# A change to a kernel

A Trainium2 kernel in raw Bass. Each change is traced through the code before it is run; then its result is given, and at the end why.

## The inputs

From the reference program:

~~~python
D_MODEL = 1024
BATCH = 1
SEQ = 512
DEPTH = 2
HEAD_DIM = 64
GROUP_HEADS = 4
GROUP_WIDTH = GROUP_HEADS * HEAD_DIM
N_MIXERS = 4
MIX_WIDTH = N_MIXERS * GROUP_WIDTH
DIFF_HALF = HEAD_DIM // 2
MLSTM_CHUNK = 64
MLSTM_CONV = 4
HGRN_KEY = 64
HGRN_CHUNK = 16
NSA_KV_DIM = HEAD_DIM
CMP_LEN = 32
CMP_STRIDE = 16
SEL_BLOCK = 64
SEL_TOPK = 16
WINDOW = 512
Q_BLOCK = 128
N_GROUPS = 4
EXPERTS_PER_GROUP = 8
TOPK_IN_GROUP = 2
D_EXPERT = 256
EPS = 1e-6
NEG_INF = -1e30
LB_FLOOR = 1e-30
F32 = jnp.float32
IN_WIDTHS = (
    GROUP_WIDTH, GROUP_WIDTH, GROUP_WIDTH,
    GROUP_WIDTH, GROUP_WIDTH, GROUP_WIDTH, GROUP_HEADS, GROUP_HEADS, GROUP_WIDTH,
    GROUP_HEADS * HGRN_KEY, GROUP_HEADS * HGRN_KEY, GROUP_WIDTH, GROUP_WIDTH,
    GROUP_WIDTH, 6 * NSA_KV_DIM, 3 * GROUP_HEADS,
)
IN_COLS = sum(IN_WIDTHS)
kernel_name = "hymba_style_diffattn_mlstm_hgrn2_nsa_hmoe"
~~~

The reference program's inputs, by name, type and shape:

~~~text
x: float32 [1, 512, 1024]
norm_mix: float32 [2, 1024]
norm_ffn: float32 [2, 1024]
w_in: float32 [2, 1024, 3476]
w_out: float32 [2, 1024, 1024]
diff_q_gain: float32 [2, 32]
diff_k_gain: float32 [2, 32]
diff_lambda: float32 [2, 4, 32]
diff_sub_gain: float32 [2, 4, 64]
mlstm_conv: float32 [2, 4, 512]
mlstm_gate_bias: float32 [2, 2, 4]
mlstm_out_gain: float32 [2, 4, 64]
hgrn_lower_bounds: float32 [2, 256]
hgrn_out_gain: float32 [2, 4, 64]
nsa_cmp_pos: float32 [2, 2, 32, 64]
nsa_cmp_w1: float32 [2, 2, 2048, 64]
nsa_cmp_w2: float32 [2, 2, 64, 64]
nsa_q_gain: float32 [2, 64]
nsa_k_gain: float32 [2, 3, 64]
nsa_out_gain: float32 [2, 4, 64]
moe_w_group: float32 [2, 1024, 4]
moe_b_group: float32 [2, 4]
moe_w_expert: float32 [2, 1024, 32]
moe_b_expert: float32 [2, 32]
moe_w_gate: float32 [2, 4, 8, 1024, 256]
moe_w_up: float32 [2, 4, 8, 1024, 256]
moe_w_down: float32 [2, 4, 8, 256, 1024]
~~~

## The kernel

This version passes the check below. Parts that the changes do not touch are left out, as marked.

~~~python
import math
from contextlib import ExitStack
import numpy as np
import concourse.bass as bass
from concourse import mybir
F32 = mybir.dt.float32
I32 = mybir.dt.int32
ALU = mybir.AluOpType
ACT = mybir.ActivationFunctionType
AX = mybir.AxisListType
LAYERS, SEQ, DIM = 2, 512, 1024
P = 128
NC = SEQ // P
KD = DIM // P
HEADS, HD = 4, 64
GW = HEADS * HD
HALF = HD // 2
IN_COLS = 3476
EPS = 1e-6
NEG = -1e30
CMP_LEN, CMP_STRIDE = 32, 16
NCMP = (SEQ - CMP_LEN) // CMP_STRIDE + 1
EXPERTS, GROUPS, PER_GROUP, FF = 32, 4, 8, 256
HB = 32
NB = SEQ // HB
LEVELS = 5
LN_SPLIT = 2.0 ** 50
AQ, AK, AV, BV, BI, BF, BO, CI, CG, DQ, KS, VS, KW, VW, DG, PW = (
    0, 256, 512, 768, 1024, 1028, 1032, 1288, 1544, 1800, 2056, 2120, 2184, 2248, 2312, 2324)
W_IN = [(0, 512), (2824, 384), (3208, 268), (512, 256), (768, 512), (1800, 512), (1280, 260), (1540, 260),
        (2312, 512)]
PROJ = [
# ... lines 33 to 42 left out
LOADS = len(W_IN) + 2
R_DQ, R_DK, R_NQ, R_NK, R_OG, R_BG, R_BE, R_LAM, RW = 0, 32, 64, 128, 320, 1344, 1348, 1380, 1508
C_NM, C_NF, C_CONV, C_POS, C_LB, C_GB, CW = 0, 8, 16, 32, 64, 68, 70
K_ID, K_LVL, K_CAUS, K_CMPB, K_CMPV, K_SEG, K_IOTA, KW_ALL = (
    0, 128, 896, 1024, 1520, 1644, 2156, 2164)
MAPS = []
# ... lines 49 to 54 left out
ITERS = [(m, c) for m in range(len(MAPS)) for c in range(NC)]
ST = 1200
MOE_UNROLL = 2
MOE_TILES = 12 * MOE_UNROLL
MOE_TURNS = EXPERTS // MOE_UNROLL
WOFF = [0, 512, 896, 1152]
ROOTS = 5
# ... lines 62 to 71 left out
def psum_plan():
    at, n = {}, 0
    def add(key):
        nonlocal n
        at[key] = n
        n += 1
    for l in range(LAYERS):
# ... lines 79 to 100 left out
        for kind, i in attention_order():
# ... lines 102 to 129 left out
        at[(l, "moe")] = n
        n += MOE_TILES * MOE_TURNS
    return at
class Steps:
    def __init__(self, eng, own):
        self.eng, self.own, self.n = eng, own, {}
    def count(self, ins, sem):
        ins.then_inc(sem, 1)
        self.n[id(sem)] = self.n.get(id(sem), 0) + 1
        return self.n[id(sem)]
    def then(self, ins, sem=None):
        sem = self.own if sem is None else sem
        self.eng.wait_ge(sem, self.count(ins, sem))
def build(nc, d, out):
    ctx = ExitStack()
    with ctx:
        def sb(name, shape, dt=F32):
            return ctx.enter_context(nc.sbuf_tensor(name, shape, dt))
        def sem(name):
            return ctx.enter_context(nc.semaphore(name))
        X = sb("X", [P, NC, DIM])
        hT = sb("hT", [P, KD, SEQ])
        K = sb("K", [P, KW_ALL])
        R = sb("R", [P, RW])
        C = sb("C", [P, CW])
        M = sb("area", [P, 39008])
        st = sb("stats", [P, ST])
        def area(a, shape):
            n = int(np.prod(shape))
            v = M[:, a:a + n]
            if len(shape) == 2:
                v = v.rearrange("p (a b) -> p a b", a=shape[0])
            if len(shape) == 3:
                v = v.rearrange("p (a b c) -> p a b c", a=shape[0], b=shape[1])
            return v
        tok = area(0, [NC, DIM])
        Pn = area(4096, [NC, PW])
        wring = area(13392, [2, KD, 512])
        bias = area(21584, [8, 512])
        QKT = area(25680, [8, SEQ])
# ... lines 170 to 181 left out
        WT = area(25680, [2, 1280])
        D = area(28240, [2, SEQ])
        E = area(35932, [2, SEQ])
# ... lines 185 to 191 left out
        A = area(31836, [HEADS, SEQ])
        St = area(21584, [2, 16, P])
        ering = area(0, [2, 6144])
        h2n = area(24576, [NC, DIM])
        actT = area(28672, [2, 2, SEQ])
        sil = area(30720, [2, SEQ])
        wr = area(31744, [KD, 36])
        rt = area(32100, [NC, 36])
        ident = K[:, K_ID:K_ID + P]
        caus = K[:, K_CAUS:K_CAUS + P]
        psum = [ctx.enter_context(nc.psum_tensor(f"bank{i}", [P, 512], F32)) for i in range(8)]
        at = psum_plan()
        at_st = [0]
        def small(*shape):
            n = int(np.prod(shape))
            v = st[:, at_st[0]:at_st[0] + n]
            at_st[0] += n
            if len(shape) == 2:
                v = v.rearrange("p (a b) -> p a b", a=shape[0])
            if len(shape) == 3:
                v = v.rearrange("p (a b c) -> p a b c", a=shape[0], b=shape[1])
            return v
# ... lines 214 to 223 left out
        rbest, rsecond, rmark, gprob, rx1 = (small(NC) for _ in range(5))
        ghot, rx0 = small(NC, GROUPS), small(NC, GROUPS)
        hot1, hot2, l8 = (small(NC, PER_GROUP) for _ in range(3))
        rx = (rx0, rx1)
        gate = small(NC, GROUPS, PER_GROUP)
        assert at_st[0] <= ST
        names = """h2_ready const_in x_in par_in w1_in bias_in wr_in out_done
# ... lines 231 to 234 left out
        full = [sem(f"bank_full{i}") for i in range(8)]
        free = [sem(f"bank_free{i}") for i in range(8)]
        w_in_sem = [sem(f"w_in{i}") for i in range(2)]
        e_in = [sem(f"expert_in{i}") for i in range(MOE_UNROLL)]
        def take(eng, key):
            n = at[key]
            if n >= 8:
                eng.wait_ge(free[n % 8], n // 8)
            return psum[n % 8]
        def filled(ins, key):
            ins.then_inc(full[at[key] % 8], 1)
        def ready(eng, key):
            n = at[key]
            eng.wait_ge(full[n % 8], n // 8 + 1)
            return psum[n % 8]
        def release(ins, key):
            ins.then_inc(free[at[key] % 8], 1)
        def copied(eng, key):
            n = at[key]
            eng.wait_ge(free[n % 8], n // 8 + 1)
        def experts_done(eng, l):
            n = at[(l, "moe")] + MOE_TILES - 1
            eng.wait_ge(free[n % 8], n // 8 + 1 + MOE_TILES // 8 * (MOE_TURNS - 1))
        def x_ready(eng, l):
            if l:
                experts_done(eng, l - 1)
            else:
                eng.wait_ge(s["x_in"], 16)
        PTILES = []
        for g, parts in enumerate(PROJ):
            for kind, a, n, what in parts:
                for c in range(NC if kind == "n" else 1):
                    PTILES.append((g, kind, a, n, what, c, what == "kv" or len(PTILES) % 2 == 1))
        def ptile(l, g, kind, what, c):
            return (l, "pn", g, c) if kind == "n" else (l, "pt", what)
        LAST_OF = {g: ptile(0, *[(t[0], t[1], t[4], t[5]) for t in PTILES if t[0] == g][-1])[1:]
# ... lines 271 to 275 left out
        block = ctx.enter_context(nc.Block())
        @block.sync
        def _(sp):
            sp.dma_start(X[:, :, :], d["x"].rearrange("(c p) n -> p c n", p=P)).then_inc(s["x_in"], 16)
            sp.dma_start(K[:, :], d["constants"]).then_inc(s["const_in"], 16)
            def load_expert(l, e, u):
                for n, name in enumerate(("moe_w_gate", "moe_w_up")):
                    sp.dma_start(ering[:, u, 2048 * n:2048 * n + 2048].rearrange("p (k f) -> p k f", k=KD),
                                 d[name][l, bass.ds(e, 1)].rearrange("e (k p) f -> p (e k) f", p=P)) \
                        .then_inc(e_in[u], 16)
                sp.dma_start(ering[:, u, 4096:6144].rearrange("p (k f) -> p k f", k=2),
                             d["moe_w_down"][l, bass.ds(e, 1)].rearrange("e (k p) f -> p (e k) f", p=P)) \
                    .then_inc(e_in[u], 16)
            for l in range(LAYERS):
                if l:
                    experts_done(sp, l - 1)
                sp.dma_start(R[:, :], d["rows"][l:l + 1, :].to_broadcast([P, RW])).then_inc(s["par_in"], 16)
                sp.dma_start(C[:, :], d["columns"][l]).then_inc(s["par_in"], 16)
                for n in range(LOADS):
                    j = l * LOADS + n
                    if n >= 2:
                        ready(sp, (l,) + LAST_OF[n - 2])
                    if n < len(W_IN):
                        a, w = W_IN[n]
                        src = d["w_in"][l, :, a:a + w].rearrange("(k p) n -> p k n", p=P)
                    else:
                        w = 512
                        a = 512 * (n - len(W_IN))
                        src = d["w_out"][l, :, a:a + w].rearrange("(k p) n -> p k n", p=P)
                    sp.dma_start(wring[:, j % 2, :, 0:w], src).then_inc(w_in_sem[j % 2], 16)
                    if n == 1:
                        for i in range(2):
                            sp.dma_start(w1[:, i], d["nsa_cmp_w1"][l, i].rearrange("(j p) m -> p j m", p=P)) \
                                .then_inc(s["w1_in"], 16)
                        sp.dma_start(w2[0:HD, :, :], d["nsa_cmp_w2"][l].rearrange("j k m -> k j m")) \
                            .then_inc(s["w1_in"], 16)
                        sp.dma_start(bias[:, :, :], d["alibi"].rearrange("p (n m) -> p n m", n=8)) \
                            .then_inc(s["bias_in"], 16)
                copied(sp, (l, "wo", NC - 1, 1))
                sp.dma_start(wr[:, :, 0:GROUPS], d["moe_w_group"][l].rearrange("(k p) n -> p k n", p=P)) \
                    .then_inc(s["wr_in"], 16)
                sp.dma_start(wr[:, :, GROUPS:], d["moe_w_expert"][l].rearrange("(k p) n -> p k n", p=P)) \
                    .then_inc(s["wr_in"], 16)
                base = at[(l, "moe")]
                for u in range(MOE_UNROLL):
                    load_expert(l, u, u)
                with sp.Fori(0, MOE_TURNS - 1) as turn:
                    for u in range(MOE_UNROLL):
                        n = base + 12 * u + 11
                        sp.wait_ge(full[n % 8], turn * (MOE_TILES // 8) + n // 8 + 1)
                        load_expert(l, turn * MOE_UNROLL + MOE_UNROLL + u, u)
            experts_done(sp, LAYERS - 1)
            sp.dma_start(out.rearrange("(c p) n -> p c n", p=P), X[:, :, :]).then_inc(s["out_done"], 16)
            sp.wait_ge(s["out_done"], 16)
        @block.tensor
        def _(pe):
            def to_channels(l, name, src):
                for k in range(KD):
                    t = take(pe, (l, name, k))
# ... lines 335 to 337 left out
            def loaded(j):
                pe.wait_ge(w_in_sem[j % 2], 16 * (j // 2 + 1))
# ... lines 340 to 496 left out
            def experts(l):
                base = at[(l, "moe")]
                per = MOE_TILES // 8
                with pe.Fori(0, MOE_TURNS) as turn:
                    for u in range(MOE_UNROLL):
                        w = ering[:, u, :]
                        pe.wait_ge(e_in[u], turn * 48 + 48 * (l * MOE_TURNS + 1))
                        for j in range(4):
                            n = base + 12 * u + j
                            pe.wait_ge(free[n % 8], turn * per + n // 8)
                            t = psum[n % 8]
                            fh, gu = j // 2, j % 2
                            for k in range(KD):
                                a = 2048 * gu + FF * k + P * fh
                                last = pe.matmul(t[:, :], w[:, a:a + P], hT[:, k, :],
                                                 start=(k == 0), stop=(k == KD - 1))
                            last.then_inc(full[n % 8], 1)
                        for j in (1, 3):
                            n = base + 12 * u + j
                            pe.wait_ge(free[n % 8], turn * per + n // 8 + 1)
                        for j in range(8):
                            n = base + 12 * u + 4 + j
                            pe.wait_ge(free[n % 8], turn * per + n // 8)
                            t = psum[n % 8]
                            c, dh = j // 2, j % 2
                            for k in range(2):
                                last = pe.matmul(t[:, :], actT[:, u, k, c * P:(c + 1) * P],
                                                 w[:, 4096 + 1024 * k + 512 * dh:4096 + 1024 * k + 512 * dh + 512],
                                                 start=(k == 0), stop=(k == 1))
                            last.then_inc(full[n % 8], 1)
            pe.wait_ge(s["const_in"], 16)
            for l in range(LAYERS):
                pe.wait_ge(s["h_ready"], l + 1)
# ... lines 530 to 559 left out
                for k in range(KD):
                    copied(pe, (l, "h2", k))
                pe.wait_ge(s["wr_in"], 32 * (l + 1))
                t = take(pe, (l, "rt"))
                for c in range(NC):
# ... lines 565 to 568 left out
                experts(l)
        @block.scalar
        def _(act):
# ... lines 572 to 575 left out
            def root(l, u, a):
                act.wait_ge(s["mean"], ROOTS * l + u + 1)
                act.activation(a, a, ACT.Sqrt).then_inc(s["root"], 1)
            def evens(l, name, col):
                for k in range(0, KD, 2):
                    t = ready(act, (l, name, k))
# ... lines 582 to 586 left out
            act.wait_ge(s["const_in"], 16)
            for l in range(LAYERS):
                x_ready(act, l)
                squares(l, tok)
                root(l, 0, ms[:, 0:NC])
                act.wait_ge(s["par_in"], 32 * (l + 1))
                evens(l, "ht", C_NM)
                for g, kind, a, n, what, c, vector in PTILES:
# ... lines 595 to 682 left out
                base = at[(l, "moe")]
                per = MOE_TILES // 8
                with act.Fori(0, MOE_TURNS) as turn:
                    for u in range(MOE_UNROLL):
                        for fh in range(2):
                            n = base + 12 * u + 2 * fh
                            p = n + 1 - 12
                            act.wait_ge(free[p % 8], turn * per + p // 8 + 1)
                            act.wait_ge(full[n % 8], turn * per + n // 8 + 1)
                            act.activation(sil[:, fh, :], psum[n % 8][:, :], ACT.Silu).then_inc(free[n % 8], 1)
        @block.vector
        def _(dve):
# ... lines 695 to 714 left out
            def mul(o, a, c):
                return dve.tensor_tensor(o, a, c, ALU.mult)
# ... lines 717 to 1013 left out
            def route(l):
                t = ready(dve, (l, "rt"))
                release(dve.tensor_tensor(rt[:, :, :], t[:, 0:36 * NC].rearrange("p (c n) -> p c n", c=NC),
                                          R[:, R_BG:R_BG + 36].rearrange("p (o n) -> p o n", o=1)
                                          .to_broadcast([P, NC, 36]), ALU.add), (l, "rt"))
                copied(dve, (l, "rt"))
                desc = K[:, K_IOTA:K_IOTA + PER_GROUP].rearrange("p (o n) -> p o n", o=1)
                def col(v, n):
                    return v.rearrange("p (c o) -> p c o", o=1).to_broadcast([P, NC, n])
                def first_best(v, n, best, hot):
                    then(dve.tensor_reduce(best, v, AX.X, ALU.max))
                    then(dve.tensor_tensor(hot, v, col(best, n), ALU.is_equal))
                    then(mul(hot, hot, desc[:, :, PER_GROUP - n:].to_broadcast([P, NC, n])))
                    then(dve.tensor_reduce(rmark, hot, AX.X, ALU.max))
                    then(dve.tensor_tensor(hot, hot, col(rmark, n), ALU.is_equal))
                first_best(rt[:, :, 0:GROUPS], GROUPS, rbest, ghot)
                dve.tensor_tensor(rx[0], rt[:, :, 0:GROUPS], col(rbest, GROUPS), ALU.subtract).then_inc(s["rt_x"], 1)
                dve.wait_ge(s["rt_e"], 2 * l + 1)
                then(dve.tensor_reduce(gprob, rx[0], AX.X, ALU.add))
                then(dve.reciprocal(gprob, gprob))
                gh4 = ghot.rearrange("p c (g o) -> p c g o", o=1).to_broadcast([P, NC, GROUPS, PER_GROUP])
                then(mul(gate[:, :, :, :], rt[:, :, GROUPS:].rearrange("p c (g e) -> p c g e", g=GROUPS), gh4))
                then(dve.tensor_reduce(l8, gate[:, :, :, :].rearrange("p c g e -> p c e g"), AX.X, ALU.add))
                first_best(l8, PER_GROUP, rbest, hot1)
                then(dve.scalar_tensor_tensor(l8, hot1, -3e38, l8, ALU.mult, ALU.add))
                first_best(l8, PER_GROUP, rsecond, hot2)
                dve.tensor_tensor(rx[1], rsecond, rbest, ALU.subtract).then_inc(s["rt_x"], 1)
                dve.wait_ge(s["rt_e"], 2 * l + 2)
                then(dve.tensor_scalar(rbest, rx[1], 1.0, None, ALU.add))
                then(dve.reciprocal(rbest, rbest))
                then(mul(gprob, gprob, rbest))
                then(mul(rx[1], rx[1], gprob))
                then(mul(hot1, hot1, col(gprob, PER_GROUP)))
                then(mul(hot2, hot2, col(rx[1], PER_GROUP)))
                then(dve.tensor_tensor(hot1, hot1, hot2, ALU.add))
                h4 = hot1.rearrange("p c (o e) -> p c o e", o=1).to_broadcast([P, NC, GROUPS, PER_GROUP])
                then(mul(gate[:, :, :, :], h4, gh4))
            def experts(l):
                base = at[(l, "moe")]
                per = MOE_TILES // 8
                G = gate[:, :, :, :].rearrange("p c g e -> p c (g e)")
                with dve.Fori(0, MOE_TURNS) as turn:
                    for u in range(MOE_UNROLL):
                        for fh in range(2):
                            n = base + 12 * u + 2 * fh
                            dve.wait_ge(free[n % 8], turn * per + n // 8 + 1)
                            dve.wait_ge(full[(n + 1) % 8], turn * per + (n + 1) // 8 + 1)
                            mul(actT[:, u, fh, :], sil[:, fh, :], psum[(n + 1) % 8][:, :]) \
                                .then_inc(free[(n + 1) % 8], 1)
                        for j in range(8):
                            n = base + 12 * u + 4 + j
                            c, dh = j // 2, j % 2
                            dve.wait_ge(full[n % 8], turn * per + n // 8 + 1)
                            x = X[:, c, 512 * dh:512 * dh + 512]
                            dve.scalar_tensor_tensor(x, psum[n % 8][:, :],
                                                     G[:, c, bass.ds(turn * MOE_UNROLL + u, 1)], x,
                                                     ALU.mult, ALU.add).then_inc(free[n % 8], 1)
            dve.wait_ge(s["const_in"], 16)
            for l in range(LAYERS):
                x_ready(dve, l)
                normalise(l, 0, tok, s["h_ready"])
                dve.wait_ge(s["par_in"], 32 * (l + 1))
                odds(l, "ht", C_NM)
                for g, kind, a, n, what, c, vector in PTILES:
# ... lines 1078 to 1111 left out
_NAMED = ["x", "w_in", "w_out", "nsa_cmp_w1", "nsa_cmp_w2", "moe_w_group", "moe_w_expert",
          "moe_w_gate", "moe_w_up", "moe_w_down"]
def _constants():
# ... lines 1115 to 1118 left out
    s_, t_ = p[:, None], p[None, :]
# ... lines 1120 to 1126 left out
    tokens = P * np.arange(NC)[None, :, None] + p[:, None, None]
# ... lines 1128 to 1135 left out
    d = (p[:, None] + (SEQ - P) - np.arange(SEQ)[None, :]).astype(np.float32)
# ... lines 1137 to 1151 left out
def kernel(**inputs):
# ... lines 1153 to 1162 left out
    d = {n: nc.dram_tensor(n, a.shape, mybir.dt.from_np(a.dtype), kind="ExternalInput").ap()
         for n, a in arrays.items()}
    out = nc.dram_tensor("out", (SEQ, DIM), F32, kind="ExternalOutput").ap()
# ... lines 1166 to 1169 left out
~~~

## The check

Each version is built for the chip and then run in the instruction-level simulator with its race detector on. The run must end, and the outputs must be finite and agree with the reference within bounds. A version can fail by a data race, a semaphore race, a deadlock, NaN or inf, wrong values, a read of memory that it has not written, or a refusal by the build. The simulator fills memory that was never written with NaN and refuses most reads of bytes that still belong to an earlier tile.

## Change 1, to the kernel above

~~~diff
--- before.py
+++ after.py
@@ -43,8 +43,10 @@
 LOADS = len(W_IN) + 2
 R_DQ, R_DK, R_NQ, R_NK, R_OG, R_BG, R_BE, R_LAM, RW = 0, 32, 64, 128, 320, 1344, 1348, 1380, 1508
 C_NM, C_NF, C_CONV, C_POS, C_LB, C_GB, CW = 0, 8, 16, 32, 64, 68, 70
-K_ID, K_LVL, K_CAUS, K_CMPB, K_CMPV, K_SEG, K_IOTA, KW_ALL = (
-    0, 128, 896, 1024, 1520, 1644, 2156, 2164)
+K_ID, K_LVL, K_CAUS, K_CMPB, K_CMPV, K_SEG, K_IOTA = (
+    0, 128, 896, 1024, 1520, 1644, 2156)
+K_SLOT, K_BLK, K_THR, K_UP, K_FOLD, K_T2, K_T4, K_HALF, K_OOB, KW_ALL = (
+    2164, 2292, 2344, 2352, 2480, 2544, 2552, 2560, 2561, 2562)
 MAPS = []
 for _h in range(HEADS):
     for _c in range(2):
@@ -53,10 +55,12 @@
     for _c in range(2):
         MAPS.append((4 + _h // 2, 6 + _c, 64 * (_h % 2), HD, (VS, VW)[_c], HEADS + _h, 12 + _h))
 ITERS = [(m, c) for m in range(len(MAPS)) for c in range(NC)]
-ST = 1200
-MOE_UNROLL = 2
-MOE_TILES = 12 * MOE_UNROLL
-MOE_TURNS = EXPERTS // MOE_UNROLL
+ST = 1560
+SLOTS = 64
+BLOCKS = 48
+TABW = BLOCKS + 4
+OUTSIDE = 8192
+PEEL = 4
 WOFF = [0, 512, 896, 1152]
 ROOTS = 5
 def attention_order():
@@ -127,8 +131,8 @@
         for k in range(KD):
             add((l, "h2", k))
         add((l, "rt"))
-        at[(l, "moe")] = n
-        n += MOE_TILES * MOE_TURNS
+        add((l, "rk"))
+        add((l, "rb"))
     return at
 class Steps:
     def __init__(self, eng, own):
@@ -191,14 +195,35 @@
         kn = area(30800, [2, NC, P])
         A = area(31836, [HEADS, SEQ])
         St = area(21584, [2, 16, P])
-        ering = area(0, [2, 6144])
-        h2n = area(24576, [NC, DIM])
-        actT = area(28672, [2, 2, SEQ])
-        sil = area(30720, [2, SEQ])
-        wr = area(31744, [KD, 36])
-        rt = area(32100, [NC, 36])
+        wgu = area(0, [2, KD, 2 * FF])
+        wdn = area(8192, [2, 2, DIM])
+        h2n = area(13392, [NC, DIM])
+        gi = area(21584, [TABW]).bitcast(I32)
+        si = area(21636, [TABW]).bitcast(I32)
+        ebt = area(21688, [TABW])[0:1, :].bitcast(I32)
+        hots = area(21744, [NC, 2 * EXPERTS])
+        hots8 = area(21744, [2 * NC, EXPERTS])
+        rk = area(22000, [NC + 1, EXPERTS])
+        nblk = area(22160, [EXPERTS])
+        bend = area(22192, [EXPERTS])
+        bst = area(22224, [EXPERTS])
+        selsum = area(22256, [NC, EXPERTS])
+        oslot = area(22384, [2 * NC, P])
+        oblk = area(23408, [2 * NC, 3, TABW])
+        tab = area(24656, [3, TABW])
+        rtmp = area(25680, [BLOCKS * EXPERTS])
+        yc = area(25680, [NC, 2 * DIM])
+        wr = area(33872, [KD, 36])
+        rt = area(34160, [NC, 36])
+        hg = area(34304, [2, 512])
+        hgT = area(35328, [2, 4, P])
+        au = area(36352, [2, 512])
+        ysb = area(37376, [2, 512])
+        sil = area(38400, [2, P])
+        actT = area(38656, [2, P])
         ident = K[:, K_ID:K_ID + P]
         caus = K[:, K_CAUS:K_CAUS + P]
+        index = sb("index", [P, 2, 2], I32)
         psum = [ctx.enter_context(nc.psum_tensor(f"bank{i}", [P, 512], F32)) for i in range(8)]
         at = psum_plan()
         at_st = [0]
@@ -226,16 +251,24 @@
         hot1, hot2, l8 = (small(NC, PER_GROUP) for _ in range(3))
         rx = (rx0, rx1)
         gate = small(NC, GROUPS, PER_GROUP)
+        rank, blk, quot = (small(2 * NC) for _ in range(3))
+        ebf = small(TABW)
+        oblk8 = small(2 * NC, EXPERTS)
         assert at_st[0] <= ST
-        names = """h2_ready const_in x_in par_in w1_in bias_in wr_in out_done
+        names = """h2_ready h2_out sel_ready ob_ready route_ready x_new const_in x_in par_in w1_in bias_in wr_in out_done
             act_own dve_own ss mean root h_ready kvs qkn_ready ck_n cs_x cs_e cs_p gsig exp_done
             lam_d lam_e conv_m silu_m gate_a gate_b gate_r en_d vm_ready md me w_ready
             lb_a lb_b hsig hF hln hx he hqk hst hq_in sq ysq y_ready rt_x rt_e""".split()
         s = {n: sem(n) for n in names}
         full = [sem(f"bank_full{i}") for i in range(8)]
         free = [sem(f"bank_free{i}") for i in range(8)]
+        yc_in = [sem(f"yc_in{c}") for c in range(NC)]
         w_in_sem = [sem(f"w_in{i}") for i in range(2)]
-        e_in = [sem(f"expert_in{i}") for i in range(MOE_UNROLL)]
+        moe = [{n: sem(f"{n}_{l}") for n in """tr_full tr_copied au_full au_copied fold_full silu_done act_ready
+            y_full y_copied gather0 gather1 scatter0 scatter1 gu_in0 gu_in1 dn_in0 dn_in1 gather_index scatter_index""".split()}
+               for l in range(LAYERS)]
+        h_rows = nc.dram_tensor("h_rows", (2 * SEQ, 512), F32, kind="Internal").ap()
+        y_rows = nc.dram_tensor("y_rows", (4 * SEQ, 512), F32, kind="Internal").ap()
         def take(eng, key):
             n = at[key]
             if n >= 8:
@@ -252,14 +285,22 @@
         def copied(eng, key):
             n = at[key]
             eng.wait_ge(free[n % 8], n // 8 + 1)
-        def experts_done(eng, l):
-            n = at[(l, "moe")] + MOE_TILES - 1
-            eng.wait_ge(free[n % 8], n // 8 + 1 + MOE_TILES // 8 * (MOE_TURNS - 1))
         def x_ready(eng, l):
             if l:
-                experts_done(eng, l - 1)
+                eng.wait_ge(s["x_new"], l)
             else:
                 eng.wait_ge(s["x_in"], 16)
+        def pairs(eng, l):
+            eng.wait_ge(s["route_ready"], l + 1)
+            return eng.value_load(ebt[0:1, BLOCKS:BLOCKS + 1], min_val=7, max_val=BLOCKS // 2 - 1)
+        def gathered(e, u):
+            return 16 * (e // 2 + 1) if isinstance(e, int) else e * 8 + (16 - 8 * u)
+        def blocks(eng, last_pair, step):
+            for e in range(PEEL):
+                step(e, e % 2)
+            with eng.Fori(PEEL // 2, last_pair + 1) as turn:
+                for u in range(2):
+                    step(turn * 2 + u, u)
         PTILES = []
         for g, parts in enumerate(PROJ):
             for kind, a, n, what in parts:
@@ -278,31 +319,52 @@
         def _(sp):
             sp.dma_start(X[:, :, :], d["x"].rearrange("(c p) n -> p c n", p=P)).then_inc(s["x_in"], 16)
             sp.dma_start(K[:, :], d["constants"]).then_inc(s["const_in"], 16)
-            def load_expert(l, e, u):
-                for n, name in enumerate(("moe_w_gate", "moe_w_up")):
-                    sp.dma_start(ering[:, u, 2048 * n:2048 * n + 2048].rearrange("p (k f) -> p k f", k=KD),
-                                 d[name][l, bass.ds(e, 1)].rearrange("e (k p) f -> p (e k) f", p=P)) \
-                        .then_inc(e_in[u], 16)
-                sp.dma_start(ering[:, u, 4096:6144].rearrange("p (k f) -> p k f", k=2),
-                             d["moe_w_down"][l, bass.ds(e, 1)].rearrange("e (k p) f -> p (e k) f", p=P)) \
-                    .then_inc(e_in[u], 16)
+            def load_in(l, n):
+                j = l * LOADS + n
+                if n >= 2:
+                    ready(sp, (l,) + LAST_OF[n - 2])
+                if n < len(W_IN):
+                    a, w = W_IN[n]
+                    src = d["w_in"][l, :, a:a + w].rearrange("(k p) n -> p k n", p=P)
+                else:
+                    w = 512
+                    a = 512 * (n - len(W_IN))
+                    src = d["w_out"][l, :, a:a + w].rearrange("(k p) n -> p k n", p=P)
+                sp.dma_start(wring[:, j % 2, :, 0:w], src).then_inc(w_in_sem[j % 2], 16)
+            def load_experts(l):
+                m = moe[l]
+                last_pair = pairs(sp, l)
+                def step(e, u):
+                    x = sp.value_load(ebt[0:1, bass.ds(e, 1)], min_val=0, max_val=EXPERTS - 1)
+                    if not isinstance(e, int) or e >= 2:
+                        sp.wait_ge(m["au_full"], e - 1)
+                    for i, name in enumerate(("moe_w_gate", "moe_w_up")):
+                        sp.dma_start(wgu[:, u, :, FF * i:FF * (i + 1)],
+                                     d[name][l, bass.ds(x, 1)].rearrange("e (k p) f -> p (e k) f", p=P)) \
+                            .then_inc(m[f"gu_in{u}"], 16)
+                    if not isinstance(e, int) or e >= 2:
+                        sp.wait_ge(m["y_full"], e - 1)
+                    sp.dma_start(wdn[:, u, :, :],
+                                 d["moe_w_down"][l, bass.ds(x, 1)].rearrange("e (k p) f -> p (e k) f", p=P)) \
+                        .then_inc(m[f"dn_in{u}"], 16)
+                blocks(sp, last_pair, step)
+                if l + 1 < LAYERS:
+                    for i in range(2):
+                        load_in(l + 1, i)
+                for u in range(2):
+                    sp.wait_ge(m[f"scatter{u}"], last_pair * 16 + 16)
+                sp.wait_ge(m["y_full"], last_pair * 2 + 2)
+                for c in range(NC):
+                    sp.dma_start(yc[:, c, :], y_rows[4 * P * c:4 * P * (c + 1), :]
+                                 .rearrange("(p j) n -> p (j n)", j=4)).then_inc(yc_in[c], 16)
             for l in range(LAYERS):
                 if l:
-                    experts_done(sp, l - 1)
+                    sp.wait_ge(s["x_new"], l)
                 sp.dma_start(R[:, :], d["rows"][l:l + 1, :].to_broadcast([P, RW])).then_inc(s["par_in"], 16)
                 sp.dma_start(C[:, :], d["columns"][l]).then_inc(s["par_in"], 16)
                 for n in range(LOADS):
-                    j = l * LOADS + n
-                    if n >= 2:
-                        ready(sp, (l,) + LAST_OF[n - 2])
-                    if n < len(W_IN):
-                        a, w = W_IN[n]
-                        src = d["w_in"][l, :, a:a + w].rearrange("(k p) n -> p k n", p=P)
-                    else:
-                        w = 512
-                        a = 512 * (n - len(W_IN))
-                        src = d["w_out"][l, :, a:a + w].rearrange("(k p) n -> p k n", p=P)
-                    sp.dma_start(wring[:, j % 2, :, 0:w], src).then_inc(w_in_sem[j % 2], 16)
+                    if l == 0 or n >= 2:
+                        load_in(l, n)
                     if n == 1:
                         for i in range(2):
                             sp.dma_start(w1[:, i], d["nsa_cmp_w1"][l, i].rearrange("(j p) m -> p j m", p=P)) \
@@ -316,15 +378,11 @@
                     .then_inc(s["wr_in"], 16)
                 sp.dma_start(wr[:, :, GROUPS:], d["moe_w_expert"][l].rearrange("(k p) n -> p k n", p=P)) \
                     .then_inc(s["wr_in"], 16)
-                base = at[(l, "moe")]
-                for u in range(MOE_UNROLL):
-                    load_expert(l, u, u)
-                with sp.Fori(0, MOE_TURNS - 1) as turn:
-                    for u in range(MOE_UNROLL):
-                        n = base + 12 * u + 11
-                        sp.wait_ge(full[n % 8], turn * (MOE_TILES // 8) + n // 8 + 1)
-                        load_expert(l, turn * MOE_UNROLL + MOE_UNROLL + u, u)
-            experts_done(sp, LAYERS - 1)
+                sp.wait_ge(s["h2_ready"], l + 1)
+                sp.dma_start(h_rows.rearrange("(c p t) n -> p c (t n)", p=P, t=2), h2n[:, :, :]) \
+                    .then_inc(s["h2_out"], 16)
+                load_experts(l)
+            sp.wait_ge(s["x_new"], LAYERS)
             sp.dma_start(out.rearrange("(c p) n -> p c n", p=P), X[:, :, :]).then_inc(s["out_done"], 16)
             sp.wait_ge(s["out_done"], 16)
         @block.tensor
@@ -494,36 +552,79 @@
                                                  St[64 * o:64 * o + HD, hp, i, 64 * o:64 * o + HD],
                                                  start=False, stop=True, tile_position=(64 * o, j * HB))
                         filled(last, (l, "ho", c, o))
+            def route(l):
+                t = take(pe, (l, "rk"))
+                pe.wait_ge(s["sel_ready"], l + 1)
+                one = K[:, K_IOTA + PER_GROUP - 1:K_IOTA + PER_GROUP].to_broadcast([P, P])
+                for c in range(NC + 1):
+                    before = min(c, NC)
+                    for i in range(before):
+                        last = pe.matmul(t[:, EXPERTS * c:EXPERTS * (c + 1)], one, selsum[:, i, :],
+                                         start=(i == 0), stop=(c == NC and i == NC - 1))
+                    if c < NC:
+                        last = pe.matmul(t[:, EXPERTS * c:EXPERTS * (c + 1)], K[:, K_UP:K_UP + P], selsum[:, c, :],
+                                         start=(c == 0), stop=True)
+                filled(last, (l, "rk"))
+                t = take(pe, (l, "rb"))
+                pe.wait_ge(s["ob_ready"], l + 1)
+                for i in range(2 * NC):
+                    last = pe.matmul(t[:, 0:3 * TABW], oslot[:, i, :],
+                                     oblk[:, i, :, :].rearrange("p a b -> p (a b)"),
+                                     start=(i == 0), stop=(i == 2 * NC - 1))
+                filled(last, (l, "rb"))
             def experts(l):
-                base = at[(l, "moe")]
-                per = MOE_TILES // 8
-                with pe.Fori(0, MOE_TURNS) as turn:
-                    for u in range(MOE_UNROLL):
-                        w = ering[:, u, :]
-                        pe.wait_ge(e_in[u], turn * 48 + 48 * (l * MOE_TURNS + 1))
-                        for j in range(4):
-                            n = base + 12 * u + j
-                            pe.wait_ge(free[n % 8], turn * per + n // 8)
-                            t = psum[n % 8]
-                            fh, gu = j // 2, j % 2
-                            for k in range(KD):
-                                a = 2048 * gu + FF * k + P * fh
-                                last = pe.matmul(t[:, :], w[:, a:a + P], hT[:, k, :],
-                                                 start=(k == 0), stop=(k == KD - 1))
-                            last.then_inc(full[n % 8], 1)
-                        for j in (1, 3):
-                            n = base + 12 * u + j
-                            pe.wait_ge(free[n % 8], turn * per + n // 8 + 1)
-                        for j in range(8):
-                            n = base + 12 * u + 4 + j
-                            pe.wait_ge(free[n % 8], turn * per + n // 8)
-                            t = psum[n % 8]
-                            c, dh = j // 2, j % 2
-                            for k in range(2):
-                                last = pe.matmul(t[:, :], actT[:, u, k, c * P:(c + 1) * P],
-                                                 w[:, 4096 + 1024 * k + 512 * dh:4096 + 1024 * k + 512 * dh + 512],
-                                                 start=(k == 0), stop=(k == 1))
-                            last.then_inc(full[n % 8], 1)
+                m = moe[l]
+                last_pair = pairs(pe, l)
+                for i in range(8):
+                    last = max(v for v in at.values() if v % 8 == i and v <= at[(l, "rb")])
+                    pe.wait_ge(free[i], last // 8 + 1)
+                def turn_tokens(e, u):
+                    half = e // 2 if isinstance(e, int) else None
+                    pe.wait_ge(m[f"gather{u}"], gathered(e, u))
+                    if not isinstance(e, int) or e >= 2:
+                        pe.wait_ge(m["tr_copied"], e - 1)
+                    for k in range(4):
+                        last = pe.transpose(psum[u][:, k * P:(k + 1) * P], hg[:, u, k * P:(k + 1) * P], ident)
+                    last.then_inc(m["tr_full"], 1)
+                def down(e, u):
+                    static = isinstance(e, int)
+                    pe.wait_ge(m["act_ready"], e + 1)
+                    pe.wait_ge(m[f"dn_in{u}"], gathered(e, u))
+                    if not static or e >= 2:
+                        pe.wait_ge(m["y_copied"], e - 1)
+                    for k in range(2):
+                        for j in range(2):
+                            last = pe.matmul(psum[6 + u][SLOTS * j:SLOTS * (j + 1), :],
+                                             actT[:, u, SLOTS * k:SLOTS * (k + 1)],
+                                             wdn[:, u, k, 512 * j:512 * (j + 1)], start=(k == 0), stop=(k == 1),
+                                             tile_position=(0, SLOTS * j))
+                    last.then_inc(m["y_full"], 1)
+                def step(e, u):
+                    static = isinstance(e, int)
+                    pe.wait_ge(m["tr_copied"], e + 1)
+                    pe.wait_ge(m[f"gu_in{u}"], gathered(e, u) * 2)
+                    if not static or e >= 2:
+                        pe.wait_ge(m["au_copied"], e - 1)
+                    for k in range(4):
+                        for j in range(2):
+                            last = pe.matmul(psum[2 + u][SLOTS * j:SLOTS * (j + 1), :],
+                                             hgT[:, u, k, SLOTS * j:SLOTS * (j + 1)], wgu[:, u, 4 * j + k, :],
+                                             start=(k == 0), stop=(k == 3), tile_position=(0, SLOTS * j))
+                    last.then_inc(m["au_full"], 1)
+                    turn_tokens(e + 1, 1 - u)
+                    if not static or e >= 1:
+                        down(e - 1, 1 - u)
+                    pe.wait_ge(m["au_copied"], e + 1)
+                    if not static or e >= 2:
+                        pe.wait_ge(m["act_ready"], e - 1)
+                    for k in range(4):
+                        last = pe.matmul(psum[4 + u][:, SLOTS * k:SLOTS * (k + 1)], au[:, u, k * P:(k + 1) * P],
+                                         K[:, K_FOLD:K_FOLD + SLOTS], start=True, stop=True)
+                    last.then_inc(m["fold_full"], 1)
+                turn_tokens(0, 0)
+                blocks(pe, last_pair, step)
+                pe.wait_ge(m["gather1"], last_pair * 16 + 32)
+                down(last_pair * 2 + 1, 1)
             pe.wait_ge(s["const_in"], 16)
             for l in range(LAYERS):
                 pe.wait_ge(s["h_ready"], l + 1)
@@ -566,7 +667,42 @@
                         last = pe.matmul(t[:, 36 * c:36 * c + 36], hT[:, k, c * P:(c + 1) * P], wr[:, k, :],
                                          start=(k == 0), stop=(k == KD - 1))
                 filled(last, (l, "rt"))
+                route(l)
                 experts(l)
+        @block.gpsimd
+        def _(pool):
+            last_h_row, last_y_row = pool.to_reg(2 * SEQ - 1), pool.to_reg(4 * SEQ - 1)
+            for l in range(LAYERS):
+                m = moe[l]
+                last_pair = pairs(pool, l)
+                pool.wait_ge(s["h2_out"], 16 * (l + 1))
+                def next_column(table, i, e, u, done, filled):
+                    if not isinstance(e, int) or e >= 1:
+                        pool.wait_ge(m[f"{done}{1 - u}"], gathered(e - 1, 1 - u))
+                    pool.wait_ge(m[filled], e + 1)
+                    pool.tensor_copy(index[:, i, 1 - u:2 - u], table[:, bass.ds(e + 1, 1)]).then_inc(m[filled], 1)
+                def gather(e, u):
+                    if not isinstance(e, int) or e >= 2:
+                        pool.wait_ge(m["tr_full"], e - 1)
+                    next_column(gi, 0, e, u, "gather", "gather_index")
+                    pool.indirect_dma_start(
+                        out=hg[:, u, :], out_offset=None, in_=h_rows,
+                        in_offset=bass.IndirectOffsetOnAxis(ap=index[:, 0, u:u + 1], axis=0),
+                        bounds_check=last_h_row, oob_is_err=False).then_inc(m[f"gather{u}"], 16)
+                def step(e, u):
+                    gather(e + 2, u)
+                    pool.wait_ge(m["y_copied"], e + 1)
+                    next_column(si, 1, e, u, "scatter", "scatter_index")
+                    pool.indirect_dma_start(
+                        out=y_rows, out_offset=bass.IndirectOffsetOnAxis(ap=index[:, 1, u:u + 1], axis=0),
+                        in_=ysb[:, u, :], in_offset=None,
+                        bounds_check=last_y_row, oob_is_err=False).then_inc(m[f"scatter{u}"], 16)
+                for i, table in enumerate((gi, si)):
+                    pool.tensor_copy(index[:, i, 0:1], table[:, 0:1]) \
+                        .then_inc(m[("gather_index", "scatter_index")[i]], 1)
+                for e in range(2):
+                    gather(e, e)
+                blocks(pool, last_pair, step)
         @block.scalar
         def _(act):
             sc = Steps(act, s["act_own"])
@@ -584,6 +720,28 @@
                     else:
                         ins = act.activation(hT[:, k, :], t[:, :], ACT.Copy, scale=C[:, col + k:col + k + 1])
                     release(ins, (l, name, k))
+            def experts(l):
+                m = moe[l]
+                last_pair = pairs(act, l)
+                def outputs(e, u):
+                    act.wait_ge(m["y_full"], e + 1)
+                    if not isinstance(e, int) or e >= 2:
+                        act.wait_ge(m[f"scatter{u}"], gathered(e - 2, u))
+                    act.activation(ysb[:, u, :], psum[6 + u][:, :], ACT.Copy).then_inc(m["y_copied"], 1)
+                def step(e, u):
+                    static = isinstance(e, int)
+                    act.wait_ge(m["au_full"], e + 1)
+                    if not static or e >= 2:
+                        act.wait_ge(m["fold_full"], e - 1)
+                    act.activation(au[:, u, :], psum[2 + u][:, :], ACT.Copy).then_inc(m["au_copied"], 1)
+                    if not static or e >= 1:
+                        outputs(e - 1, 1 - u)
+                    act.wait_ge(m["fold_full"], e + 1)
+                    if not static or e >= 2:
+                        act.wait_ge(m["act_ready"], e - 1)
+                    act.activation(sil[:, u, :], psum[4 + u][:, 0:P], ACT.Silu).then_inc(m["silu_done"], 1)
+                blocks(act, last_pair, step)
+                outputs(last_pair * 2 + 1, 1)
             act.wait_ge(s["const_in"], 16)
             for l in range(LAYERS):
                 x_ready(act, l)
@@ -680,16 +838,7 @@
                     act.wait_ge(s["rt_x"], 2 * l + i + 1)
                     a = rx[i]
                     act.activation(a, a, ACT.Exp).then_inc(s["rt_e"], 1)
-                base = at[(l, "moe")]
-                per = MOE_TILES // 8
-                with act.Fori(0, MOE_TURNS) as turn:
-                    for u in range(MOE_UNROLL):
-                        for fh in range(2):
-                            n = base + 12 * u + 2 * fh
-                            p = n + 1 - 12
-                            act.wait_ge(free[p % 8], turn * per + p // 8 + 1)
-                            act.wait_ge(full[n % 8], turn * per + n // 8 + 1)
-                            act.activation(sil[:, fh, :], psum[n % 8][:, :], ACT.Silu).then_inc(free[n % 8], 1)
+                experts(l)
         @block.vector
         def _(dve):
             sv = Steps(dve, s["dve_own"])
@@ -1043,31 +1192,95 @@
                 then(dve.reciprocal(rbest, rbest))
                 then(mul(gprob, gprob, rbest))
                 then(mul(rx[1], rx[1], gprob))
-                then(mul(hot1, hot1, col(gprob, PER_GROUP)))
-                then(mul(hot2, hot2, col(rx[1], PER_GROUP)))
-                then(dve.tensor_tensor(hot1, hot1, hot2, ALU.add))
-                h4 = hot1.rearrange("p c (o e) -> p c o e", o=1).to_broadcast([P, NC, GROUPS, PER_GROUP])
-                then(mul(gate[:, :, :, :], h4, gh4))
+                for i, hot in enumerate((hot1, hot2)):
+                    last = mul(hots[:, :, EXPERTS * i:EXPERTS * (i + 1)].rearrange("p c (g e) -> p c g e", g=GROUPS),
+                               hot.rearrange("p c (o e) -> p c o e", o=1).to_broadcast([P, NC, GROUPS, PER_GROUP]),
+                               gh4)
+                then(last)
+                dve.tensor_tensor(selsum[:, :, :], hots[:, :, 0:EXPERTS], hots[:, :, EXPERTS:], ALU.add) \
+                    .then_inc(s["sel_ready"], 1)
+                t = ready(dve, (l, "rk"))
+                release(dve.tensor_copy(rk[:, :, :].rearrange("p a b -> p (a b)"), t[:, 0:(NC + 1) * EXPERTS]),
+                        (l, "rk"))
+                copied(dve, (l, "rk"))
+                thr = K[:, K_THR:K_THR + 8].rearrange("p (o n) -> p o n", o=1)
+                def up(v, n):
+                    return v.rearrange("p (a o) -> p a o", o=1).to_broadcast([v.shape[0], v.shape[1], n])
+                cmp = rtmp[:, 0:8 * EXPERTS].rearrange("p (a b) -> p a b", b=8)
+                then(dve.tensor_tensor(cmp, up(rk[:, NC, :], 8), thr.to_broadcast([P, EXPERTS, 8]), ALU.is_gt))
+                then(dve.tensor_reduce(nblk, cmp, AX.X, ALU.add))
+                then(dve.tensor_tensor_scan(bend, K[:, K_IOTA + PER_GROUP - 1:K_IOTA + PER_GROUP]
+                                            .to_broadcast([P, EXPERTS]), nblk, 0.0, ALU.mult, ALU.add))
+                then(dve.tensor_tensor(bst, bend, nblk, ALU.subtract))
+                for i in range(2):
+                    last = mul(oslot[:, i::2, 0:EXPERTS], hots8[:, i::2, :], rk[:, 0:NC, :])
+                mul(oblk8, hots8[:, :, :], bst.rearrange("p (o e) -> p o e", o=1).to_broadcast([P, 2 * NC, EXPERTS]))
+                then(dve.memset(hg[:, :, :], 0.0))
+                dve.tensor_reduce(rank, oslot[:, :, 0:EXPERTS], AX.X, ALU.add)
+                then(dve.tensor_reduce(blk, oblk8, AX.X, ALU.add))
+                c8 = rtmp[:, 0:64].rearrange("p (a b) -> p a b", b=8)
+                then(dve.tensor_tensor(c8, up(rank, 8), thr.to_broadcast([P, 8, 8]), ALU.is_ge))
+                then(dve.tensor_reduce(quot, c8, AX.X, ALU.add))
+                then(dve.tensor_tensor(blk, blk, quot, ALU.add))
+                dve.tensor_scalar(blk, blk, -1.0, None, ALU.add)
+                then(dve.tensor_scalar(quot, quot, -float(SLOTS), float(SLOTS), ALU.mult, ALU.add))
+                then(dve.tensor_tensor(rank, rank, quot, ALU.add))
+                dve.tensor_tensor(oslot[:, :, :], K[:, K_SLOT:K_SLOT + P].rearrange("p (o n) -> p o n", o=1)
+                                  .to_broadcast([P, 8, P]), up(rank, P), ALU.is_equal)
+                then(dve.tensor_tensor(oblk[:, :, 2, :], K[:, K_BLK:K_BLK + TABW].rearrange("p (o n) -> p o n", o=1)
+                                       .to_broadcast([P, 8, TABW]), up(blk, TABW), ALU.is_equal))
+                mul(oblk[:, :, 0, :], oblk[:, :, 2, :], up(K[:, K_T2:K_T2 + 8], TABW))
+                mul(oblk[:, :, 1, :], oblk[:, :, 2, :], up(K[:, K_T4:K_T4 + 8], TABW)).then_inc(s["ob_ready"], 1)
+                eb = rtmp[0:1, :].rearrange("p (b e) -> p b e", e=EXPERTS)
+                be = bend[0:1, :]
+                then(dve.tensor_tensor(eb, be.rearrange("p (o e) -> p o e", o=1).to_broadcast([1, BLOCKS, EXPERTS]),
+                                       up(K[0:1, K_BLK:K_BLK + BLOCKS], EXPERTS), ALU.is_le))
+                then(dve.tensor_reduce(ebf[0:1, 0:BLOCKS], eb, AX.X, ALU.add))
+                then(dve.tensor_scalar(ebf[0:1, 0:BLOCKS], ebf[0:1, 0:BLOCKS], float(EXPERTS - 1), None, ALU.min))
+                then(dve.tensor_tensor(rtmp[0:1, 0:BLOCKS // 2 - 1], be[:, EXPERTS - 1:].to_broadcast([1, BLOCKS // 2 - 1]),
+                                       K[0:1, K_BLK + 2:K_BLK + BLOCKS:2], ALU.is_gt))
+                then(dve.tensor_reduce(ebf[0:1, BLOCKS:BLOCKS + 1], rtmp[0:1, 0:BLOCKS // 2 - 1], AX.X, ALU.add))
+                dve.tensor_copy(ebt[0:1, 0:BLOCKS + 1], ebf[0:1, 0:BLOCKS + 1])
+                t = ready(dve, (l, "rb"))
+                release(dve.tensor_copy(tab[:, :, :].rearrange("p a b -> p (a b)"), t[:, 0:3 * TABW]), (l, "rb"))
+                copied(dve, (l, "rb"))
+                then(dve.tensor_scalar(tab[:, 2, :], tab[:, 2, :], -1.0, 1.0, ALU.mult, ALU.add))
+                then(dve.tensor_scalar(tab[:, 2, :], tab[:, 2, :], K[:, K_OOB:K_OOB + 1],
+                                       K[:, K_HALF:K_HALF + 1], ALU.mult, ALU.add))
+                for i in range(2):
+                    last = dve.tensor_tensor(tab[:, i, :], tab[:, i, :], tab[:, 2, :], ALU.add)
+                then(last)
+                dve.tensor_copy(gi, tab[:, 0, :])
+                dve.tensor_copy(si, tab[:, 1, :]).then_inc(s["route_ready"], 1)
             def experts(l):
-                base = at[(l, "moe")]
-                per = MOE_TILES // 8
-                G = gate[:, :, :, :].rearrange("p c g e -> p c (g e)")
-                with dve.Fori(0, MOE_TURNS) as turn:
-                    for u in range(MOE_UNROLL):
-                        for fh in range(2):
-                            n = base + 12 * u + 2 * fh
-                            dve.wait_ge(free[n % 8], turn * per + n // 8 + 1)
-                            dve.wait_ge(full[(n + 1) % 8], turn * per + (n + 1) // 8 + 1)
-                            mul(actT[:, u, fh, :], sil[:, fh, :], psum[(n + 1) % 8][:, :]) \
-                                .then_inc(free[(n + 1) % 8], 1)
-                        for j in range(8):
-                            n = base + 12 * u + 4 + j
-                            c, dh = j // 2, j % 2
-                            dve.wait_ge(full[n % 8], turn * per + n // 8 + 1)
-                            x = X[:, c, 512 * dh:512 * dh + 512]
-                            dve.scalar_tensor_tensor(x, psum[n % 8][:, :],
-                                                     G[:, c, bass.ds(turn * MOE_UNROLL + u, 1)], x,
-                                                     ALU.mult, ALU.add).then_inc(free[n % 8], 1)
+                m = moe[l]
+                last_pair = pairs(dve, l)
+                gain = C[:, C_NF:C_NF + KD].rearrange("p (j k o) -> p k j o", j=2, o=1) \
+                    .to_broadcast([P, 4, 2, SLOTS])
+                def tokens(e, u):
+                    static = isinstance(e, int)
+                    dve.wait_ge(m["tr_full"], e + 1)
+                    if not static or e >= 2:
+                        dve.wait_ge(m["au_full"], e - 1)
+                    mul(hgT[:, u].rearrange("p k (j n) -> p k j n", j=2),
+                        psum[u][:, :].rearrange("p (k j n) -> p k j n", k=4, j=2), gain) \
+                        .then_inc(m["tr_copied"], 1)
+                def step(e, u):
+                    tokens(e + 1, 1 - u)
+                    dve.wait_ge(m["silu_done"], e + 1)
+                    if not isinstance(e, int) or e >= 2:
+                        dve.wait_ge(m["y_full"], e - 1)
+                    mul(actT[:, u, :], sil[:, u, :], psum[4 + u][:, P:2 * P]).then_inc(m["act_ready"], 1)
+                tokens(0, 0)
+                blocks(dve, last_pair, step)
+                for c in range(NC):
+                    dve.wait_ge(yc_in[c], 16 * (l + 1))
+                    for j, w in enumerate((gprob, rx[1])):
+                        ins = dve.scalar_tensor_tensor(X[:, c, :], yc[:, c, DIM * j:DIM * (j + 1)], w[:, c:c + 1],
+                                                       X[:, c, :], ALU.mult, ALU.add)
+                        if j == 0:
+                            then(ins)
+                ins.then_inc(s["x_new"], 1)
             dve.wait_ge(s["const_in"], 16)
             for l in range(LAYERS):
                 x_ready(dve, l)
@@ -1133,6 +1346,16 @@
     k[:, K_CMPV:K_CMPV + NC * NCMP] = v.reshape(P, -1)
     k[:, K_SEG:K_SEG + SEQ] = np.arange(SEQ) % HB != 0
     k[:, K_IOTA:K_IOTA + PER_GROUP] = np.arange(PER_GROUP, 0, -1)
+    k[:, K_SLOT:K_SLOT + P] = np.arange(P) % SLOTS
+    k[:, K_BLK:K_BLK + TABW] = np.arange(TABW)
+    k[:, K_THR:K_THR + 8] = SLOTS * np.arange(8)
+    k[:, K_UP:K_UP + P] = s_ < t_
+    k[:, K_FOLD:K_FOLD + SLOTS] = s_ % SLOTS == np.arange(SLOTS)[None, :]
+    token = P * (np.arange(2 * NC) // 2)[None, :] + s_
+    k[:, K_T2:K_T2 + 2 * NC] = 2 * token
+    k[:, K_T4:K_T4 + 2 * NC] = 4 * token + 2 * (np.arange(2 * NC) % 2)[None, :]
+    k[:, K_HALF] = p // SLOTS
+    k[:, K_OOB] = OUTSIDE + p
     d = (p[:, None] + (SEQ - P) - np.arange(SEQ)[None, :]).astype(np.float32)
     al = np.stack([np.where(d >= 0, -sl * d, np.float32(NEG)) for sl in np.concatenate([diff, nsa])], 1)
     return k, al.reshape(P, -1).astype(np.float32)
~~~

### Trace

1. Hunks in order.
- Constants `K_SLOT`..`K_OOB`, `ST` 1560, `SLOTS` 64, `BLOCKS` 48, `TABW` 52, `PEEL` 4.
- `psum_plan`: keys `rk`, `rb` replace `moe`.
- New areas `wgu`..`actT`, `h2n` moved to 13392, `index`.
- New stats tiles, semaphores `moe[l]`, `yc_in`, DRAM `h_rows`, `y_rows`.
- `x_ready` on `x_new`; helpers `pairs`, `gathered`, `blocks`.
- SP: `load_in`, `load_experts`, store of `h2n`.
- PE: `route`, block pipeline on fixed banks 0-7.
- Pool: gather, scatter.
- ACT: `au`, `ysb`, `sil`.
- DVE: routing tables, `tokens`, final sum.
- `_constants`: new columns.

2. Areas. `actT` ends at 38656+256=38912, below 39008. `oblk` ends at 23408+1248=24656, where `tab` starts. `yc` spans 25680..33872. SBUF words: 4096+4096+2562+1508+70+39008+1560+4+128=53032, or 212128 bytes. A 224 KiB partition less 16 KiB scratch leaves about 212,800 bytes, a margin of about 700. It fits.

3. Does `h2n` at 13392..17488 collide with `wring` (13392..21584)? The tail `load_in(l + 1, i)` overwrites it. Readers are the `h_rows` DMA and PE `to_channels`. SP's loop waited `au_full`, which follows a gather, which follows Pool's `h2_out` wait, and PE's transposes finished before `rt`. Those loads are ordered. The write of `h2n` against the last `w_out` reads lies in omitted lines. Layer 1 keeps j=11,12 first, so the `w_in_sem` counts are unchanged.

4. PE `route`, bank `rk`. c=0: one `K_UP` matmul with start, columns 0..31. c=1: `i == 0` starts columns 32..63, then `K_UP` accumulates. Groups run one after another; the Trainium skill, PSUM page, states a start clears bits and leaves data, so finished columns survive. Size is 160 columns; `rb` is 156.

5. Routing arithmetic. `nblk` = count of thresholds 0,64,..,448 below the total = ceil(total/64). 1024 assignments give at least 16 and at most 47 blocks. The pair value counts 2,4,..,46 below B: B=16 gives 7, B=47 gives 23, inside `min_val=7, max_val=23`. Blocks 0..2·lp+1 cover B. `quot` = floor(rank/64)+1, `blk` = bst+quot−1, slot = rank−64·quot+64. Empty slots get OUTSIDE+p+half, past both bounds. Highest column read: `gather(e + 2)` with e=47 reads column 50 of 52. `y_rows` rows 4t+2i+half are all written once. `hg` is zeroed by memset before any skipped rows are read.

6. DVE neighbours without `then`. `oslot` products, `oblk8`, then `then(memset)`; `rank` reduce then `then(blk reduce)`. In each case a later DVE instruction's completion is awaited before the read. The PSUM page lists the Vector queue as strict FIFO. `ebt`, `gi` precede the `si` copy that raises `route_ready`. `selsum` raises `sel_ready`, read only by PE. The `oslot` overwrite follows `then(rank add)`. No read directly follows its writer unguarded.

7. `gathered`. e=4,u=0: 32+16=48=16·3. e=5,u=1: 40+8=48. Matches the static form. In `next_column`, `gathered(e - 1, 1 - u)`: e−1 has parity 1−u. In `outputs`, `gathered(e - 2, u)` for e=5: 3·8+8=32, scatters 1 and 3. Consistent.

8. Pool index pipeline. `gather_index` is 1 after the first copy. gather(0): waits 1, copies column 1 into slot 1 (count 2), DMA reads slot 0. gather(1): waits `gather0`≥16, index≥2, copies column 2 into slot 0, DMA reads slot 1. gather(2): waits `tr_full`≥1 (hg slot 0 consumed), `gather1`≥16, index≥3. Closed both ways. Scatter follows the same pattern with `y_copied`≥e+1.

9. Can the waits on `gather{u}` be met by different increments? gather(e+2) on slot u is issued after `tr_full`≥e+1, and PE's transpose e followed its wait on gather e. One DMA per semaphore in flight. For `scatter{u}`: scatter e issues after `y_copied`≥e+1, after ACT waited scatter e−2; Pool's own wait for scatter e−1 is in program order before scatter e+1. Pool's wait on gather e−1 likewise precedes gather e+1. `gu_in{u}` waits `gathered*2`, both DMAs; the next pair issues after `au_full`≥e−1. `dn_in` next issues after `y_full`≥e−1.

10. Deadlock? PE step e: au(e), transpose(e+1), down(e−1), fold(e). Transpose(e+1) needs gather(e+1), in Pool step e−1, after scatter(e−2), which needs `y_copied` e−1, from ACT step e−1 after down(e−2) in PE step e−1. Satisfied. SP step e waits `y_full`≥e−1, down(e−2) in PE step e−1, after the gu loads of e are issued; SP step e−1 supplied au(e−1). DVE step e: tokens(e+1) needs `tr_full` e+2 from PE step e and `au_full`≥e. down(e−1) needs `act_ready` e from DVE step e−1, needing tokens(e) and silu(e−1). No cycle.

11. Last trip, L=2·lp+1. Pool gathers up to L+2; gather(L+2) waits `tr_full`≥L+1; PE transposes up to L+1, count L+2. `gather1` total: odd e through L+2 is lp+2 DMAs, 16·lp+32, the value PE awaits. `gather0` through L+1 is awaited in `turn_tokens`. `scatter{u}` totals 16·lp+16, as SP waits. Gather L+2 writes `hg` slot 1, and PE's wait precedes down(L), hence `y_full`, `yc`, `x_new`. DVE tokens(L+1) precedes `x_new` in its queue.

12. PSUM banks. Bank u: transpose e waits `tr_copied`≥e−1. Bank 2+u: `au_copied`≥e−1; the two column halves are quadrants 0-1 and 2-3, so the interleaved starts are independent. Bank 4+u: ACT reads, then DVE after `silu_done`; PE rewrites after `act_ready`≥e−1. Bank 6+u: `y_copied`≥e−1. Entry waits `free[i]` for each bank's last key. The next layer's PE work waits `h_ready`, after `x_new`, which follows the final scatters and therefore ACT's last copy.

13. SBUF slots. `hgT`: `au_full`≥e−1. `au`: `fold_full`≥e−1. `sil`: `act_ready`≥e−1. `actT`, `wdn`: `y_full`≥e−1. `wgu`/`wdn` over `tok`, `Pn`: after `route_ready`. `yc` over `rtmp`: after `route_ready`. `y_rows` in layer 1 and `h_rows` follow `x_new`. The `ebt` loads of layer 0 against the `bias` DMA at 21584: SP waits `x_new`; ACT, PE, Pool loads precede their later increments, which chain to `x_new`.

14. Values. Gather row 2t+half: partition p holds slot p%64, channels 512·half onward. Transposed chunk k, column j·64+n is channel 512j+128k+p, matching `gain` (j k) and `wgu[4 * j + k]`. Fold sums the halves: columns 0..127 gate, 128..255 up, laid (f-half, slot). Down output half j goes to row 4t+2i+j; `yc` reads (i, half). Weights `gprob`, `rx[1]` are untouched after routing.

15. Legality. Pool touches SBUF only; indirect DMA is on Pool; DVE operations take one PSUM input; the two pointer scalars share fp32. On `value_load` as a loop bound and partition-0 register loads, the Trainium skill does not say. Semaphores grow by 38+4+5, minus 2, to about 120.

16. Forecast. No certain fault appears. The riskiest access is gather L+2 into `hg`, closed by `pe.wait_ge(m["gather1"], last_pair * 16 + 32)`. Residual risks are the detector's view of unguarded DVE neighbours and build refusals. A pass is expected.

Verdict before the run: it passes the check (chance of passing: 66 in 100).

### Result

The version failed with a data race.

~~~text
RaceCondition: Single-core race (core 0)
WRITE(area) without proper synchronization with prior op READ(area) which is Pool instruction #143, but this WRITE is only synchronized with Pool instructions through #141. The current op is SDMA packets on HWDGE queue of SP (qSPDynamicHW) engines 0,1,2,3,4,5,6,7,8,9,10,11,12,13,14,15 (#135 on engine 0).
Prior Instruction I-4888 :  PL TensorCopy out=[dt.int32@index_set:[[4, 128], [1, 1]]] in=[dt.int32@area_set:R[Pool_tmp_4893][[39008, 128], [1, 1]]]  update:S[gather_index_0]++1
Current Instruction I-247 :  SP DMACopy out=[dt.float32@area_set+21584:[[39008, 128], [1, 4096]]] in=[dt.float32@alibi_set:[[4096, 128], [1, 4096]]] queue=qSPDynamicHW mode=Copy oob_is_err=True cce_op=AluOpType.bypass single_packet=False ant_dge_precooked=True  update:S[bias_in]+=16
~~~

## Trying a fix

The message sets Pool `TensorCopy` #143, which reads `area` into `index` and raises `gather_index_0`, against SP's layer-1 `alibi` load into `area+21584`, the words of `bias`. `gi` (21584) and `si` (21636) lie there. SP is ordered only after Pool #141. On its index semaphore each `next_column(e)` waits only for earlier copies; its own increment is meant for the following call. With L = 2·last_pair+1, `gather(L+2)` ends `gather_index` at L+4, and scatter L ends `scatter_index` at L+2. No wait counts either last increment: the DMAs issued beside those copies use the other index column, and Pool issues them without having waited for those copies or drained, so waits on `gather1` or `scatter1` prove nothing about the copies. The change's `pool.tensor_copy` prefetch set this off. SP can wait for both finals; its layer tail precedes every `bias` reload.

~~~diff
--- before.py
+++ after.py
@@ -355,4 +355,6 @@
                     sp.wait_ge(m[f"scatter{u}"], last_pair * 16 + 16)
                 sp.wait_ge(m["y_full"], last_pair * 2 + 2)
+                sp.wait_ge(m["gather_index"], last_pair * 2 + 5)
+                sp.wait_ge(m["scatter_index"], last_pair * 2 + 3)
                 for c in range(NC):
                     sp.dma_start(yc[:, c, :], y_rows[4 * P * c:4 * P * (c + 1), :]
~~~

The totals are 1 + (L+3) = 2·last_pair+5 and 1 + (L+1) = 2·last_pair+3, so both waits are reached exactly and count every copy from `gi` and `si`. Pool needs nothing that SP issues afterwards, so no deadlock arises. The next layer's Pool copies into `index` also follow, through `x_new`. No space or semaphore is added. The remaining risk is another layer-1 overlap in left-out lines that this race hid; a pass is likely. Chance of passing: 82 in 100.

The patched version passed the check.

The pass confirms that both index copies are now ordered before the next layer's `bias` reload. The two waits were not tested apart, and the patched version was not run on a chip. The patch removes the reported race without undoing any part of the change, but it changes no value that the kernel computes: it only quiets the check. It gives up only the freedom to issue the `yc` loads before those copies complete. The final `gather_index` count could instead be awaited on PE, before the last `down`. The final `scatter_index` count could not: its copy waits for the last `y_copied`, which needs that `down`, so the wait would deadlock.

## Why change 1 failed

The deciding rule comes from the message: a write must be synchronized with the earlier engine's read of the same bytes. Completion of a DMA does not supply this for a copy that the issuing engine had neither waited for, by that copy's increment or a later one's, nor drained before it issued the DMA.

Before the change no Pool instruction read `area`, and `experts_done` held the next layer's loads until the experts had finished.

By the code, only the checker objects: the last copy of each table fills `index` slot 0, which no gather or scatter reads before layer 1's opening copy rewrites it.

The trace in hindsight. Step 13 came closest: "The `ebt` loads of layer 0 against the `bias` DMA at 21584: SP waits `x_new`". It checked `ebt` only, although the Pool copies read two more tables under the same reload.

Step 8 ran gathers 0 to 2 and declared "Closed both ways". That holds while a later gather follows, and fails on the last trip. Step 11 totalled `gather0`, `gather1` and `scatter{u}` there but never `gather_index` or `scatter_index`. Setting final increments against the highest wait would have shown one unawaited count each: 2·`last_pair`+5 against +4, and 2·`last_pair`+3 against +2.

The `gather1` wait that step 16 names does close the last write into `hg`. It does not close the copy issued before that DMA, which the step's list of remaining risks leaves out.

To carry over. Where a loop prefetches for the next trip and only the next trip waits on it, compare each semaphore's final count with its highest wait. Unless another wait orders the unawaited last instruction, check the bytes it reads and writes against every later use of them.
